# A change to a kernel

A Trainium2 kernel in Tile. Each change is traced through the code before it is run; then its result is given, and at the end why.

## The inputs

From the reference program:

~~~python
D_MODEL = 2048
BATCH = 1
SEQ = 256
DEPTH = 2
HEAD_DIM = 128
MIX_WIDTH = 2048
Q_BLOCK = 128
ROPE_THETA = 10000.0
EPS = 1e-6
MASKED = -1e30
FORCED = 1e9
NSA_HEADS = 8
NSA_KV_GROUPS = 2
NSA_CMP_LEN = 32
NSA_CMP_STRIDE = 16
NSA_CMP_HIDDEN = 256
NSA_SEL_LEN = 64
NSA_SEL_TOPN = 16
NSA_WINDOW = 512
DIFF_HEADS = 4
DIFF_QK_DIM = 64
DIFF_V_DIM = 128
DSA_HEADS = 12
DSA_KV_HEADS = 4
IDX_HEADS = 16
IDX_DIM = 64
DSA_TOPK_MAX = 256
MEM_HEADS = 4
MEM_LEN = 256
EVEN_SPLITS = (
    NSA_HEADS * HEAD_DIM,
    6 * NSA_KV_GROUPS * HEAD_DIM,
    NSA_HEADS * 3,
    NSA_HEADS * HEAD_DIM,
    DIFF_HEADS * 2 * DIFF_QK_DIM,
    DIFF_HEADS * 2 * DIFF_QK_DIM,
    DIFF_HEADS * DIFF_V_DIM,
    DIFF_HEADS * DIFF_V_DIM,
    MEM_HEADS * HEAD_DIM,
    MEM_HEADS * HEAD_DIM,
)
EVEN_IN = sum(EVEN_SPLITS)
ODD_IN = sum(ODD_SPLITS)
DEPTH_2 = 1
POOL_WIDTH = 1024
POOL_WINDOWS = (2, 4, 8, 16)
POOL_GROUPS = len(POOL_WINDOWS)
POOL_GROUP = POOL_WIDTH // POOL_GROUPS
def setup_inputs(seed=0):
    out = dict(first_inputs(seed))
    for name, value in second_inputs(seed + 1).items():
        if name != "x":
            out[name + "_2"] = value
    return out
def setup_inputs(seed=0):
    import zlib
    import numpy as np
    out = dict(_drawn_inputs(seed))
    spreads = {}
    factors = {'norm_gain': 3.049,
     'mem_norm_gain': 8.0,
     'mem_qk_gain': 8.0,
     'nsa_qk_gain': 8.0,
     'diff_qk_gain': 5.539,
     'diff_lambda': 7.103,
     'diff_subln_gain': 6.381,
     'dsa_qk_gain': 8.0,
     'g_mix_2': 4.806,
     'g_cross_2': 8.0,
     'g_mem_2': 8.0,
     'g_ffn_2': 64.0,
     'g_final_2': 7.839}
    for name, (base, spread) in spreads.items():
        noise = np.random.default_rng([zlib.crc32(name.encode()), seed]).standard_normal(out[name].shape)
        drawn = base * np.exp(spread * noise) if base else spread * noise
        out[name] = __import__('jax').numpy.asarray(drawn.astype(out[name].dtype))
    for name, factor in factors.items():
        out[name] = (out[name] * factor).astype(out[name].dtype)
    return out
~~~

## The kernel

This version passes the check below. Parts that the changes do not touch are left out, as marked.

~~~python
from collections import deque
from contextlib import ExitStack
import numpy as np
import concourse.bass as bass
import concourse.tile as tile
from concourse import mybir
from concourse._compat import with_exitstack
F32 = mybir.dt.float32
F32R = mybir.dt.float32r
BF = mybir.dt.bfloat16
I32 = mybir.dt.int32
U32 = mybir.dt.uint32
# ... lines 13 to 18 left out
D = 2048
# ... lines 20 to 24 left out
def _const_layout():
# ... lines 26 to 28 left out
    off, o = {}, 0
    for n, w in items:
        off[n] = (o, w)
        o += w
    return off, o
C_OFF, C_TOT = _const_layout()
def _constants():
# ... lines 36 to 75 left out
    for g, w in enumerate(WINDOWS):
# ... lines 77 to 80 left out
class Piece:
    def __init__(self, gen):
        self.gen, self.wait, self.turn = gen, (), 0
# ... lines 84 to 86 left out
class Flow:
    WINDOW = 4
    def __init__(self):
        self.side = deque()
        self.turn = 0
        self.rate = 3
    def add(self, gen):
        p = Piece(gen)
        self.side.append(p)
        return p
    def pump(self, n=None):
        ready = []
        for p in self.side:
            if p.ready():
                ready.append(p)
                if len(ready) == self.WINDOW:
                    break
        ready.sort(key=lambda p: p.turn)
        for p in ready[:self.rate if n is None else n]:
            self.turn += 1
            p.turn = self.turn
# ... lines 108 to 113 left out
    def need(self, *pieces):
        while not all(p.done for p in pieces):
            assert self.pump(), "side work waits for work that is not there"
        return pieces[0].value if len(pieces) == 1 else [p.value for p in pieces]
@with_exitstack
def stack_kernel(ctx: ExitStack, tc: tile.TileContext, io):
# ... lines 120 to 123 left out
    hp = ctx.enter_context(tc.tile_pool(name="hp", bufs=8))
    W = {"pool": ctx.enter_context(tc.tile_pool(name="wp", bufs=1)), "raw": 4, "hi": 2, "lo": 2}
    lay = ctx.enter_context(ExitStack())
    lc = lay.enter_context(tc.tile_pool(name="lc", bufs=1))
    gp = lc.tile([128, 7, KT], F32, name="gp")
    nc.sync.dma_start(gp, io["gains_p"])
    ident = cp.tile([128, 128], F32, name="ident")
    cst = lc.tile([128, C_OFF["dmul"][0] - 128], F32, name="cst")
# ... lines 132 to 134 left out
    identb = lc.tile([128, 128], BF, name="identb")
    causb = lc.tile([128, 128], BF, name="causb")
    ones = lc.tile([128, 1], F32, name="ones")
# ... lines 138 to 140 left out
    mg = lc.tile([128, 4], F32, name="mg")
    mgain = lc.tile([128, 2], F32, name="mgain")
    def load_consts():
        nc.sync.dma_start(ident, io["consts"][:, :128])
        nc.sync.dma_start(mg, io["mem_gain_p"])
        nc.sync.dma_start(cst, io["consts"][:, 128:C_OFF["dmul"][0]])
# ... lines 147 to 153 left out
    def raw_block(src, pool=None):
        n = src.shape[1]
        if pool is None:
            raw = W["pool"].tile([128, 1024], F32, name="wr", bufs=W["raw"])[:, :n]
        else:
            raw = pool.tile([128, 1024], F32, name="hT")
        nc.sync.dma_start(raw, src)
        return raw
    def split_block(src, lo_eng=None, pool=None, into=None):
        n = src.shape[1]
        raw = raw_block(src, pool)
        hi = into[0] if into else W["pool"].tile([128, 1024], F32R, name="wh", bufs=W["hi"])[:, :n]
        nc.scalar.activation(hi, raw, AF.Copy)
        lo = into[1] if into else W["pool"].tile([128, 1024], F32R, name="wl", bufs=W["lo"])[:, :n]
        (lo_eng or nc.vector).tensor_tensor(lo, raw, hi.bitcast(F32), op=OP.subtract)
        return hi, lo
    ring = [0]
    def new_pair(pool=None):
        if pool is None:
            ring[0] += 1
            pool = hp if (ring[0] - 1) % 13 < 8 else W["yp"]
        return pool.tile([128, 2, 2, 256], F32R, name="hT")
# ... lines 176 to 180 left out
    def split_T(t, src, gain):
        if gain is None:
# ... lines 183 to 188 left out
    def row_scale(A, tot, bank):
        A.rstd = sp.tile([128, 2], F32, name="rstd", bufs=3)
        power_rstd(A.rstd, tot, 1.0 / D)
        pt = bank()
        for tb in range(2):
            nc.tensor.transpose(pt[:, tb * 128:(tb + 1) * 128],
                                A.rstd[:, tb:tb + 1].to_broadcast([128, 128]), ident)
        A.bc = sp.tile([128, 256], F32, name="rbc", bufs=2)
        nc.vector.tensor_copy(A.bc, pt[:, :256])
    class Acts:
        def __init__(self, gsel, pair=new_pair):
# ... lines 200 to 203 left out
        def new(self):
            if len(self.T) % 2 == 0:
                self.two = self.pair()
            self.T.append(self.two[:, len(self.T) % 2])
# ... lines 208 to 221 left out
        for tb in range(2):
# ... lines 223 to 228 left out
    def proj_N(blks, T, psum, order=None):
        P = [psum.tile([128, 512], F32, name="pp") for _ in range(2)]
        order = order or range(len(blks))
        for i, b in enumerate(order):
            hi, lo = split_block(blks[b])
            for part in range(2):
                for j in range(2):
                    h = T[2 * b + j]
                    w = slice(j * 512, (j + 1) * 512)
                    for tb in range(2):
                        t = slice(tb * 128, (tb + 1) * 128)
                        if part == 0:
                            mm(P[tb], h[:, 0, t], hi[:, w], i == 0 and j == 0, False)
                            mm(P[tb], h[:, 1, t], hi[:, w], False, False)
                        else:
                            mm(P[tb], h[:, 0, t], lo[:, w], False, i == len(blks) - 1 and j == 1)
            fl.pump()
        return P
    def proj_T(blks, T, psum, bc, dst):
        out = []
        for u in range(2):
            P = [psum.tile([128, 512], F32, name="pp") for _ in range(2)]
            for b in range(4):
                hi, lo = split_block(blks[4 * u + b])
                for part in range(2):
                    for j in range(4):
                        k = 4 * b + j
                        for c in range(2):
                            w = slice(j * 256 + c * 128, j * 256 + (c + 1) * 128)
                            if part == 0:
                                mm(P[c], hi[:, w], T[k].rearrange("p s t -> p (s t)"), k == 0, False)
                            else:
                                mm(P[c][:, :256], lo[:, w], T[k][:, 0, :], False, k == KT - 1)
# ... lines 262 to 266 left out
            nc.gpsimd.tensor_tensor(o, o, bc[:, None, :].to_broadcast([128, 2, 256]), op=OP.mult)
            out.append(o)
        return out
    def proj_small(src, n, hT, bank):
        hi, lo = [], []
# ... lines 272 to 274 left out
        while k < KT:
            m = min(per, KT - k)
            hi, lo = split_block(src[:, k * n:(k + m) * n])
            for j in range(m):
                w = slice(j * n, (j + 1) * n)
                mm(P, hi[:, w], hT[k][:, 0, :], k == 0, False)
                mm(P, hi[:, w], hT[k][:, 1, :], False, False)
                mm(P, lo[:, w], hT[k][:, 0, :], False, k == KT - 1)
                k += 1
        return P
    def blocks(name, c):
        a = io[name]
        return [a[c, b] for b in range(a.shape[1])]
    def warm_up(bank):
        wa = lc.tile([128, 512], BF, name="wa")
        nc.vector.memset(wa, 0.0)
        wb = lc.tile([128, 1], F32, name="wb")
        nc.scalar.activation(wb, ones, AF.Copy)
        ps = bank()
        for _ in range(12):
            mm(ps, wa[:, :128], wa, True, True)
    with lay:
        W["yp"] = lay.enter_context(tc.tile_pool(name="yp", bufs=5))
# ... lines 298 to 300 left out
        def bank(n=None):
            t = sd.tile([128, 512], F32, name="sd")
            return t if n is None else t.rearrange("p (a b) -> p a b", a=n)
# ... lines 304 to 312 left out
        def evac_N(P, rstd, name="raw"):
            out = []
            for tb in range(2):
                r = t2(name)
                nc.scalar.activation(r, P[tb], AF.Copy, scale=rstd[:, tb:tb + 1])
                out.append(r)
            return out
        def head_rms(raw, nh, dim):
            ss = lc.tile([128, 8], F32, name="hss", bufs=4)
# ... lines 322 to 324 left out
            r = lc.tile([128, 8], F32, name="hr", bufs=4)
            power_rstd(r[:, :nh], ss[:, :nh], 1.0 / dim)
            return r
        def rope(out, raw, cg, sg, nh, dim):
# ... lines 329 to 332 left out
            nc.gpsimd.tensor_tensor(t1, raw, cg[:, None, :].to_broadcast([p, nh, dim]), op=OP.mult)
            nc.vector.tensor_tensor(ta[:, :, :half], raw[:, :, half:],
                                    sg[:, None, :half].to_broadcast([p, nh, half]), op=OP.mult)
            nc.vector.tensor_tensor(ta[:, :, half:], raw[:, :, :half],
                                    sg[:, None, half:].to_broadcast([p, nh, half]), op=OP.mult)
            nc.gpsimd.tensor_tensor(out, t1, ta, op=OP.add)
        def gain_tables(cg, sg, cos, sin, gain, nt, dim):
            p = cos.shape[0]
            half = dim // 2
            g = gain[:p, None, :].to_broadcast([p, nt, dim])
# ... lines 343 to 345 left out
        def transpose4(dst, src, nt, scale=None):
# ... lines 347 to 349 left out
            if scale is None:
# ... lines 351 to 353 left out
        def softmax_rows(S, n, W, sc, mult=None):
            m = lc.tile([128, 2], F32, name="smm", bufs=4)
            nc.vector.tensor_reduce(m[:, :n], S[:, :n, :W], axis=AX.X, op=OP.max)
            nb = lc.tile([128, 2], F32, name="smb", bufs=4)
# ... lines 358 to 362 left out
            l = lc.tile([128, 2], F32, name="sml", bufs=4)
            for j in range(n):
                s = sc if isinstance(sc, float) else sc[:, j:j + 1]
                if mult is None:
# ... lines 367 to 372 left out
            rl = lc.tile([128, 2], F32, name="smr", bufs=4)
# ... lines 374 to 385 left out
        def g_attn_head(qs, ks, sc, masks, causal, mult=None):
            pT = t4("pT").rearrange("p (j s t) -> p j s t", j=2, s=2)
            for tb in range(2):
                W = 128 * (tb + 1) if causal else 256
                t = slice(tb * 128, (tb + 1) * 128)
                S = bank(2)
                for j in range(2):
                    mk = masks(tb) if masks else []
                    mm(S[:, j, :W], qs[j][:, t], ks[j][:, :W], j == 0, j == 1 and not mk)
                    for i, (off, m) in enumerate(mk):
                        mm(S[:, j, off:W], identb, m, False, j == 1 and i == len(mk) - 1)
# ... lines 397 to 413 left out
        def z_in(blks, A):
            out = []
            for z in proj_T(blks, A.T, pp, A.bc, lambda u: t2p("zr")):
# ... lines 417 to 419 left out
                out.append(th)
            return out
        class Mixed:
            def __init__(self, *order):
                self.order = order
                self.T, self.piece = [None] * KT, [None] * KT
            def put(self, k, src, gain=None):
                if k % 2 == 0:
                    self.two = new_pair()
                self.T[k] = self.two[:, k % 2]
# ... lines 430 to 444 left out
        def out_proj(name, Y, src, dst, nxt):
            for c in range(4):
                row = []
                for tb in range(2):
                    t = t2("xc")
                    nc.sync.dma_start(t, src[:, tb, c * 512:(c + 1) * 512])
                    row.append(t)
                P = proj_N(blocks(name, c), Y, pp, Y.order)
# ... lines 453 to 456 left out
        def g_prep(raw, dst, nh, dim, cg=None, sg=None, q_scale=None, rows_scale=False, scale=None, nt=4, rot=None):
            for tb in range(2):
# ... lines 459 to 465 left out
                if cg is not None or rows_scale:
                    src = t2("qro")
                    o3 = src[:, :nh * dim].rearrange("p (h d) -> p h d", h=nh)
                    if cg is not None:
                        rope(o3, r3, cg[:, tb, :], sg[:, tb, :], nh, dim)
                        r3 = o3
                    if rows_scale:
                        nc.gpsimd.tensor_tensor(o3, r3, r[:, :nh, None].to_broadcast([128, nh, dim]), op=OP.mult)
# ... lines 474 to 479 left out
        def mem_kv(layer, A, src=None):
# ... lines 481 to 485 left out
            pk = fl.add(g_prep(raw, kT, 4, 128, rows_scale=True, scale=mgain[:, layer:layer + 1]))
# ... lines 487 to 490 left out
            return kT, v, pk
        def mem_q(blks, A, mem):
            raw = evac_N(proj_N(blks, A.T, pp), A.rstd)
            qT = heads4("mqT")
            qs = lc.tile([128, 2, 4], F32, name="mqs", bufs=2)
# ... lines 496 to 498 left out
            kT, v, pk = mem
            def pair(hh):
                hs = (2 * hh, 2 * hh + 1)
                yield [pq, pk]
# ... lines 503 to 507 left out
        class FromT:
# ... lines 509 to 512 left out
            def load(self):
                if self.n < 8:
# ... lines 515 to 517 left out
                    self.xs.append(t)
                    self.n += 1
            def __getitem__(self, k):
                while len(self.A.T) <= k:
# ... lines 522 to 528 left out
                    if self.acc is None:
# ... lines 530 to 545 left out
        def layer0(la, xdst, nxt):
            M, X = Acts(MG), Acts(NG)
            mem0 = mem_kv(0, M, FromT(M, io["memT"], load_consts))
            xt = FromT(X, io["xT"])
            pe = la.tile([128, 2, 32], F32, name="pe")
            nc.sync.dma_start(pe, io["cmp_pe"])
            w2 = la.tile([128, 2, 2, 128], F32, name="w2")
            nc.sync.dma_start(w2, io["cmp_w2"])
            rows = t2("rows")
            nc.sync.dma_start(rows, io["rows"][:, :512].to_broadcast([128, 512]))
            rows2 = t2("rows")
            nc.sync.dma_start(rows2, io["rows"][:, 512:1024].to_broadcast([128, 512]))
# ... lines 558 to 581 left out
            lm = lc.tile([128, 4], F32, name="lm", bufs=1)
# ... lines 583 to 594 left out
            for kv, rawT in enumerate(proj_T(W_(2), X.T, pp, X.bc, lambda u: t2p("rawT"))):
# ... lines 596 to 598 left out
                for u in range(2):
                    for g in range(2):
                        nc.vector.tensor_tensor(
                            b[:, 16 * u:16 * u + 16, g, :15], r4[:, :, g, u:u + 15],
                            pe[:, kv, 16 * u:16 * u + 16, None].to_broadcast([128, 16, 15]), op=OP.add)
                blk.append(b)
            kcT = la.tile([128, 2, 15], F32, name="kcT")
            vc = la.tile([15, 2, 128], F32, name="vc")
            def compress(kv):
                ph = bank()[:, :256]
                for i in range(8):
                    w = raw_block(io["cmp_w1"][kv, i])
# ... lines 611 to 613 left out
                    for _ in range(3):
# ... lines 615 to 638 left out
                ss = lc.tile([128, 8], F32, name="hss", bufs=4)
# ... lines 640 to 642 left out
                r = lc.tile([128, 8], F32, name="hr", bufs=4)
# ... lines 644 to 646 left out
                nc.gpsimd.tensor_tensor(ko, ko, r[:15, :2, None].to_broadcast([15, 2, 128]), op=OP.mult)
# ... lines 648 to 654 left out
            def kv_sw(c, nm):
                P = proj_N(W_(c), X.T, pp)
                kT[nm], vv[nm] = t2p("kT" + nm), t2p("v" + nm)
                raw = [t2("raw") for _ in range(2)]
# ... lines 659 to 681 left out
            def g_diff(tb):
                yield dP
                W = 128 * (tb + 1)
                t = slice(tb * 128, (tb + 1) * 128)
                o = t2("don").rearrange("p (h d) -> p h d", h=4)
                for hp2 in range(2):
                    ps, rls = [], []
                    for j in range(2):
# ... lines 690 to 696 left out
                        ps.append(p)
                        rls.append(rl)
# ... lines 699 to 722 left out
                nc.vector.tensor_tensor(o, o, r[:, :4, None].to_broadcast([128, 4, 128]), op=OP.mult)
                nc.gpsimd.tensor_tensor(o, o, subg[:, None, :].to_broadcast([128, 4, 128]), op=OP.mult)
# ... lines 725 to 727 left out
            def g_gates(Pg):
# ... lines 729 to 731 left out
                for tb in range(2):
                    pt = bank(4)
                    nc.tensor.transpose(pt[:, 0, :24], gT[:, tb * 128:(tb + 1) * 128], ident[:24, :24])
                    zg = lc.tile([128, 24], F32, name="zg", bufs=2)
# ... lines 736 to 738 left out
            def g_cprob(wait):
                yield wait
                cm = con("cmpmask").rearrange("p (t c) -> p t c", t=2)
                for tb in range(2):
# ... lines 743 to 748 left out
                    nc.vector.tensor_tensor(s, pc3, cm[:, tb, None, :].to_broadcast([128, 8, 15]), op=OP.add)
                    m = lc.tile([128, 8], F32, name="cm", bufs=2)
                    nc.vector.tensor_reduce(m, s, axis=AX.X, op=OP.max)
                    nc.vector.tensor_scalar(m, m, -1e20, None, op0=OP.max)
                    nc.vector.tensor_tensor(s, s, m[:, :, None].to_broadcast([128, 8, 15]), op=OP.subtract)
                    nc.vector.tensor_tensor(s, s, qsc[:, tb, :, None].to_broadcast([128, 8, 15]), op=OP.mult)
# ... lines 755 to 760 left out
                    nc.vector.tensor_tensor(s, s, m[:, :, None].to_broadcast([128, 8, 15]), op=OP.mult)
                    yield
            def g_nsa_head(h, wait):
# ... lines 764 to 766 left out
                for tb in range(2):
                    W = 128 * (tb + 1)
                    t = slice(tb * 128, (tb + 1) * 128)
                    S = bank(2)
                    for j, nm in enumerate(("s", "w")):
# ... lines 772 to 774 left out
                    sc = lc.tile([128, 2], F32, name="nsc", bufs=4)
                    nc.vector.tensor_copy(sc, qsc[:, tb, h:h + 1].to_broadcast([128, 2]))
# ... lines 777 to 783 left out
            def g_nsa_out(h0, pc, heads):
# ... lines 785 to 793 left out
                for hj in range(2):
# ... lines 795 to 797 left out
                    for j, nm in enumerate(("s", "w")):
# ... lines 799 to 805 left out
            def g_zb(zb, on):
                ys = []
                for tb in range(2):
# ... lines 809 to 814 left out
                    ys.append(th)
# ... lines 816 to 835 left out
            gP = fl.add(g_gates(proj_small(io["w_ag"], 24, X.T, bank)))
            nsa_q(1)
            pc = fl.add(g_cprob(cP + qP + [gP]))
            nos = []
            for h0 in range(0, 8, 2):
                hd = [fl.add(g_nsa_head(h, [kP["s"], kP["w"], gP, qP[h // 4]])) for h in (h0, h0 + 1)]
                nos.append(fl.add(g_nsa_out(h0, pc, hd)))
# ... lines 843 to 851 left out
            out_proj("w_out0", Y, io["x"], xdst, nxt)
            return mem1
        def layer1(la, X, mem1, xsrc, xdst, nxt):
            rstd, rbc = X.rstd, X.bc
            rows = t2("rows")
            nc.sync.dma_start(rows[:, :256], io["rows"][:, R_DSA:R_DSA + 256].to_broadcast([128, 256]))
# ... lines 858 to 862 left out
            for o in (0, 128):
# ... lines 864 to 866 left out
                tabs.append((cg, sg))
# ... lines 868 to 870 left out
            def index_q(c):
                raw = evac_N(proj_N(W_(c), X.T, pp), rstd)
                iqT.append(heads4("iqT"))
                iP.append(fl.add(g_prep(raw, iqT[c], 8, 64, c64, s64)))
# ... lines 875 to 897 left out
            iP.append(fl.add(g_index_k(proj_small(io["w_ik"], 80, X.T, bank))))
            index_q(1)
            selb = la.tile([128, 2, 256], BF, name="selb")
            def g_index(tb):
                yield iP
                t = slice(tb * 128, (tb + 1) * 128)
                W = 128 * (tb + 1)
                acc = la.tile([128, 256], F32, name="acc", bufs=2)
                for hh in range(8):
                    Ss = []
                    for j in range(2):
# ... lines 909 to 911 left out
                        Ss.append(S)
# ... lines 913 to 923 left out
                m8 = lc.tile([128, 8], F32, name="m8", bufs=2)
# ... lines 925 to 966 left out
        def mixer(ap2, X, xsrc, xdst, X2, nxt):
            rstd = X.rstd
            posi = lc.tile([128, 2], I32, name="posi", bufs=1)
            nc.sync.dma_start(posi, io["pos"])
            posf = lc.tile([128, 2], F32, name="posf", bufs=1)
            nc.vector.tensor_copy(posf, posi)
            ang = lc.tile([128, 2, 16], F32, name="ang", bufs=1)
# ... lines 974 to 976 left out
            for f, shift in ((0, 0.25), (1, 0.0)):
                kk = lc.tile([128, 2, 16], F32, name="angk", bufs=2)
                rr = lc.tile([128, 2, 16], F32, name="angr", bufs=2)
# ... lines 980 to 991 left out
            nc.sync.dma_start(dmul, io["consts"][:, o:o + 512].rearrange("p (t s) -> p t s", t=2))
# ... lines 993 to 995 left out
            nc.sync.dma_start(psc, io["pool_scale"])
            Y = Mixed(4, 5, 6, 7, 0, 1, 2, 3)
            def part_rope(raw, tb):
# ... lines 999 to 1001 left out
                cb = cs[:, tb, 0, None, :].to_broadcast([128, 4, 16])
                sb = cs[:, tb, 1, None, :].to_broadcast([128, 4, 16])
                for u in range(2):
                    nc.vector.tensor_tensor(a[:, :, 16 * u:16 * u + 16], r3[:, :, 16 * u:16 * u + 16], cb, op=OP.mult)
# ... lines 1006 to 1036 left out
            def pool_in(c):
                pv = evac_N(proj_N(W_(c), X.T, pp), rstd, "dv")
                return pv, raw_block(io["w_pool"][c])
            def g_pool(g, pv, wpl):
                bm = t2p("bm")
                o = C_OFF["pool"][0] + g * 512
                nc.sync.dma_start(bm, io["consts"][:, o:o + 512].rearrange("p (s t) -> p s t", s=2))
# ... lines 1044 to 1076 left out
            FromT(M2, io["mem2T"]).scale()
# ... lines 1078 to 1099 left out
        xd0, xd1 = io["xd0"], io["xd1"]
        X1, XM, XC, XP = Acts(NGM0), Acts(GMIX), Acts(GCROSS), Acts(GFFN, lambda: new_pair(hp))
        with tc.tile_pool(name="ap0", bufs=1) as ap0:
            mem1 = layer0(ap0, xd0, X1)
        with tc.tile_pool(name="ap1", bufs=1) as ap1:
            layer1(ap1, X1, mem1, xd0, xd1, XM)
        with tc.tile_pool(name="ap2", bufs=1) as ap2:
            mixer(ap2, XM, xd1, xd0, XC, XP)
        hT, rbc = XP.T, XP.bc
    peer(nc, tc, io, xd1, hT, rbc, hp, sp, W, ident, mm, split_block, proj_T, blocks, power_rstd, new_pair)
ND = 4
NC = 128 - ND
FIRST = (0, 76)
SECOND = (26, 103)
def peer(nc, tc, io, xd, hT, rbc, hp, sp, W, ident, mm, split_block, proj_T, blocks, power_rstd, new_pair):
    cd = io["cd"]
    with ExitStack() as es:
        pk = es.enter_context(tc.tile_pool(name="pk", bufs=1, reuse_waits="tile"))
# ... lines 1118 to 1128 left out
        nc.sync.dma_start(iota, io["consts"][:, o:o + 128])
        sk = carve(256).rearrange("p (a k) -> p a k", a=2)
        nc.sync.dma_start(sk, io["sub_keys"])
        eT = pk.tile([128, 2, 256], F32, name="eT")
        gP = pk.tile([128, 3, 256], F32, name="gP")
        iob = pk.tile([128, 128], BF, name="iob")
        ust = pk.tile([128, 128], BF, name="ust")
        oneb = pk.tile([128, 1], BF, name="oneb")
        row = pk.tile([128, 1], F32, name="row")
        posi = pk.tile([128, NC], I32, name="posi")
        more = pk.tile([1, 4], F32, name="more")
        flag = pk.tile([1, 1], I32, name="flag")
# ... lines 1141 to 1145 left out
        with ExitStack() as pu_stack:
# ... lines 1147 to 1150 left out
            for c in range(4):
                for q in proj_T(blocks("w_pq", c), hT, pu, rbc,
                                lambda u: carve(512).rearrange("p (j t) -> p j t", j=2)):
                    qT += [q[:, 0, :], q[:, 1, :]]
            stiles = [carve(512).rearrange("p (h k) -> p h k", h=4) for _ in range(4)]
            s2 = [carve(128) for _ in range(2)]
            cands = [carve(256) for _ in range(4)]
            v12 = [[carve(128).rearrange("p (h k) -> p h k", h=8) for _ in range(2)] for _ in range(2)]
            i12 = [[carve(128).rearrange("p (h k) -> p h k", h=8) for _ in range(2)] for _ in range(2)]
            f12 = [[carve(128).rearrange("p (h k) -> p h k", h=8) for _ in range(2)] for _ in range(2)]
            scv = [carve(128).rearrange("p (h k) -> p h k", h=8) for _ in range(2)]
            sci = [carve(128).rearrange("p (h k) -> p h k", h=8) for _ in range(2)]
            c12 = [[carve(128).rearrange("p (h k) -> p h k", h=8) for _ in range(2)] for _ in range(2)]
            e12 = [[carve(128).rearrange("p (h k) -> p h k", h=8) for _ in range(3)] for _ in range(2)]
            oh = [carve(1024).rearrange("p (h k i) -> p h k i", h=4, k=16) for _ in range(2)]
            gt = [carve(16) for _ in range(2)]
            gb = [carve(128).bitcast(BF).rearrange("p (a k) -> p a k", a=2) for _ in range(2)]
            gr = [carve(128) for _ in range(2)]
# ... lines 1169 to 1177 left out
            def topk_steps():
                n = 0
                for tb in range(2):
                    t = slice(tb * 128, (tb + 1) * 128)
                    for hg in range(2):
                        st = []
                        for a in range(2):
# ... lines 1185 to 1189 left out
                            st.append(s)
                        n += 1
                        for h in range(4):
# ... lines 1193 to 1196 left out
                            nc.gpsimd.tensor_tensor(
                                cd_.rearrange("p (i j) -> p i j", i=16),
                                v12[tb][0][:, hh, :, None].to_broadcast([128, 16, 16]),
                                v12[tb][1][:, hh, None, :].to_broadcast([128, 16, 16]), op=OP.add)
# ... lines 1201 to 1208 left out
                    io16 = iota[:, None, None, :16].to_broadcast([128, 4, 16, 16])
                    for a in range(2):
                        for hg in range(2):
                            hs = slice(4 * hg, 4 * hg + 4)
                            w = oh[hg]
                            nc.vector.tensor_tensor(w, c12[tb][a][:, hs, :, None].to_broadcast([128, 4, 16, 16]), io16,
                                                    op=OP.is_equal)
                            nc.gpsimd.tensor_tensor(w, w, f12[tb][a][:, hs, None, :].to_broadcast([128, 4, 16, 16]),
# ... lines 1217 to 1220 left out
                    nc.vector.tensor_tensor(gate, scv[tb], scv[tb][:, :, 0:1].to_broadcast([128, 8, 16]), op=OP.subtract)
# ... lines 1222 to 1225 left out
                    nc.vector.tensor_tensor(gate, gate, den[:, 8:, None].to_broadcast([128, 8, 16]), op=OP.mult)
# ... lines 1227 to 1229 left out
                    nc.vector.tensor_copy(eT[:, :, t], pt[:, :2, :])
                    g0, r = gb[tb], gr[tb]
                    nc.vector.tensor_copy(g0[:, 0, :], pt[:, 2, :])
                    nc.vector.tensor_copy(gP[:, 0, t], g0[:, 0, :])
                    nc.vector.tensor_tensor(r, pt[:, 2, :], gP[:, 0, t], op=OP.subtract)
                    yield
                    nc.vector.tensor_copy(g0[:, 1, :], r)
                    nc.vector.tensor_copy(gP[:, 1, t], g0[:, 1, :])
                    nc.vector.tensor_tensor(gP[:, 2, t], r, gP[:, 1, t], op=OP.subtract)
                    yield
            def u_block(e2, nt, pool_lo, pool_end=True):
                end = nc.gpsimd if pool_end else nc.vector
                P = pu.tile([128, 512], F32, name="pp")
                for b in range(2):
                    hi, lo = split_block(io["w_u"][e2, b], nc.gpsimd if pool_lo and b else None)
                    for j in range(8):
                        k = 8 * b + j
                        mm(P, hi[:, j * 128:(j + 1) * 128], hT[k].rearrange("p s t -> p (s t)"), k == 0, False)
                    for j in range(8):
                        k = 8 * b + j
                        mm(P[:, :256], lo[:, j * 128:(j + 1) * 128], hT[k][:, 0, :], False, k == KT - 1)
                a = pk.tile([128, 256], F32, name="ua", bufs=2)
# ... lines 1252 to 1263 left out
            while not done:
                u_block(n0, 0, True)
                n0 += 1
                for _ in range(per):
# ... lines 1268 to 1274 left out
            def g_quad(q4, n):
                ps = pq.tile([128, 4, 128], F32, name="pq")
                for u in range(4):
                    t = 4 * q4 + u
                    w = pk.tile([128, 4, 128], BF, name="oh", bufs=3)
                    nc.vector.tensor_scalar(w[:, 0, :], iob, eT[:, 0, t:t + 1], None, op0=OP.is_equal)
                    for a in range(3):
                        nc.vector.tensor_scalar(w[:, 1 + a, :], iob, eT[:, 1, t:t + 1], gP[:, a, t:t + 1],
                                                op0=OP.is_equal, op1=OP.mult)
                    for a in range(3):
                        mm(ps[:, u, :], w[:, 0, :], w[:, 1 + a, :], u == 0 and a == 0, u == 3 and a == 2)
                    mm(cnt[:, t // 128, :], w[:, 0, :], w[:, 1, :], t == 0, t == 255)
                t4 = slice(4 * q4, 4 * q4 + 4)
                v = ps.rearrange("p t e -> p e t")
                nc.vector.tensor_tensor(C[:, :n, t4], C[:, :n, t4], v[:, :n], op=OP.mult)
                if n < 128:
                    nc.scalar.activation(C[:, n:, t4], v[:, n:], AF.Copy)
            def places():
                tmp = W["pool"].tile([128, 1024], F32, name="wr", bufs=W["raw"])
                M = tmp[:, :256].bitcast(BF).rearrange("p (c e) -> p c e", c=4)
                T = tmp[:, 256:512].bitcast(BF).rearrange("p (c e) -> p c e", c=4)
                X = tmp[:, 512:1024].rearrange("p (c e) -> p c e", c=4)
                e = slice(0, NC)
                nc.vector.tensor_scalar(X[:, :2, e], cnt[:, :, e], 0.0, None, op0=OP.is_gt)
                nc.vector.tensor_tensor(M[:, 1, e], X[:, 0, e], X[:, 1, e], op=OP.mult)
                nc.vector.tensor_tensor(M[:, 0, e], X[:, 0, e], M[:, 1, e], op=OP.subtract)
                nc.vector.tensor_tensor(M[:, 2, e], X[:, 1, e], M[:, 1, e], op=OP.subtract)
                nc.vector.tensor_tensor(X[:, 2, e], X[:, 0, e], M[:, 2, e], op=OP.add)
                nc.vector.tensor_scalar(M[:, 3, e], X[:, 2, e], -1.0, 1.0, op0=OP.mult, op1=OP.add)
                pt = pq.tile([128, 4, 128], F32, name="pq")
                for c in range(4):
                    mm(pt[:NC, 0, c:c + 1], M[:, c, e], oneb, c == 0, c == 3)
                nc.vector.tensor_copy(T[:NC], pt[:NC, 0, :4, None].to_broadcast([NC, 4, 128]))
                ps = pq.tile([128, 4, 128], F32, name="pq")
                for c in range(4):
                    mm(ps[:, c, e], ust, M[:, c, e], c == 0, False)
                    for d in range(c):
                        mm(ps[:, c, e], T[:NC, d, :], oneb[:NC].to_broadcast([NC, NC]), False, False)
                    mm(ps[:, c, e], T[:NC, c, :], ust[:NC, e], False, c == 3)
                nc.vector.tensor_tensor(X[:, :, e], M[:, :, e], ps[:, :, e], op=OP.mult)
                at = tmp[:, 256:256 + NC]
                nc.vector.tensor_reduce(at, X[:, :, e].rearrange("p c e -> p e c"), axis=AX.X, op=OP.add)
                nc.vector.tensor_copy(posi, at)
                nc.vector.tensor_scalar(more[:, 0:1], ps[:1, 1, 0:1], -1.0, 128.0 * SECOND[0], op0=OP.mult, op1=OP.add)
                nc.vector.tensor_scalar(more[:, 1:2], ps[:1, 2, 0:1], -128.0 * FIRST[1], None, op0=OP.add)
                nc.vector.tensor_scalar(more[:, 2:3], ps[:1, 3, 0:1], -128.0 * SECOND[1], None, op0=OP.add)
                nc.vector.tensor_reduce(more[:, 3:4], more[:, 0:3], axis=AX.X, op=OP.max)
                nc.vector.tensor_scalar(flag, more[:, 3:4], 0.0, None, op0=OP.is_gt)
            sent = [0]
            def send(e2):
                i = nc.gpsimd.indirect_dma_start(cd, bass.IndirectOffsetOnAxis(posi[:, e2:e2 + 1], 0), C[:, e2, :],
                                                 None).ins
                tc.declare_no_dep(i, group="rows", reason="every row has a place of its own")
                tc.add_to_no_dep_group("rows", i)
                sent[0] += 1
            q4, q_end = 0, 98
            for e2 in range(n0, 128):
                u_block(e2, 4 * q4, False, q4 < 64)
                while q4 < 64 and q4 * (q_end - n0) < 64 * (e2 + 1 - n0):
                    g_quad(q4, e2 + 1)
                    q4 += 1
                    if q4 == 64:
                        places()
                if q4 == 64:
                    for _ in range(6):
                        if sent[0] < min(e2, NC):
                            send(sent[0])
            while sent[0] < NC:
                send(sent[0])
            assert q4 == 64
        py_pool = es.enter_context(tc.tile_pool(name="py", bufs=1, space=PSUM, reuse_waits="tile"))
        py = [[None] * 4 for _ in range(2)]
        for d in (2, 3, 0, 1):
            for tb in range(2):
                py[tb][d] = py_pool.tile([128, 512], F32, name=f"py{tb}{d}")
        def halves(dst, src):
            nc.scalar.activation(dst[:, 0, :], src, AF.Copy)
            nc.vector.tensor_tensor(dst[:, 1, :], src, dst[:, 0, :].bitcast(F32), op=OP.subtract)
        def product(c2, b, hi, lo, tbs, first=False, off=0):
            for tb in tbs:
                t = slice(tb * 128 - off, (tb + 1) * 128 - off)
                for j in range(2):
                    o = py[tb][2 * b + j]
                    w = slice(j * 512, (j + 1) * 512)
                    mm(o, c2[:, 0, t], hi[:, w], first, False)
                    mm(o, c2[:, 1, t], hi[:, w], False, False)
            for tb in tbs:
# ... lines 1362 to 1383 stand in the diff
                product(c2, b, hi, lo, (0, 1), first=i == 0)
# ... lines 1385 to 1396 stand in the diff
                off = 128 * tbs[0]
                halves(c2[:, :, :128], c[:, off:off + 128])
            return c2, v, off
        def packed(j, tbs):
            c2, v, off = fetch(j, tbs)
# ... lines 1402 to 1441 stand in the diff
                    hi, lo = ws[c // 2]
                    w = slice(c % 2 * 512, (c % 2 + 1) * 512)
                    mm(py[tb][c], c2[:, 0, t], hi[:, w], False, False)
                    mm(py[tb][c], c2[:, 1, t], hi[:, w], False, False)
                    mm(py[tb][c], c2[:, 0, t], lo[:, w], False, i == 1)
                nc.vector.tensor_tensor(y[:, c, :], y[:, c, :], py[tb][c], op=OP.add)
                junk = sp.tile([128, 512], BF, name="junk", bufs=1)
                nc.scalar.activation(junk, y[:, c, :], AF.Square, accum_out=ss[:, c:c + 1])
            for c in (0, 2):
                nc.vector.tensor_tensor(y[:, c, :], y[:, c, :], g[:, c, :], op=OP.mult)
            tot = sp.tile([128, 2], F32, name="xtot", bufs=2)[:, :1]
            nc.vector.tensor_reduce(tot, ss, axis=AX.X, op=OP.add)
# ... lines 1454 to 1465 stand in the diff
        m, e = np.frexp(rest)
        c = float(np.ldexp(np.floor(np.ldexp(m, 9)), int(e) - 9))
        out.append(c)
        rest -= c
    out.append(float(np.float32(rest)))
    return out
def _blocks(w, cols, turned=()):
    w = np.asarray(w)
    def chunk(c, n):
        return w[:, c:c + n].reshape(-1, 1024 // n, 128, n).transpose(0, 2, 1, 3).reshape(-1, 128, 1024)
    return np.stack([np.concatenate([chunk(c, 256), chunk(c + 256, 256)]) if i in turned else chunk(c, 512)
                     for i, c in enumerate(cols)])
def _prep(inp):
    a = {}
    def rows(v):
        return np.ascontiguousarray(v.reshape(2, 128, D).transpose(1, 0, 2))
    def pk(v):
        return v.reshape(KT, 128).T
    def colsT(v):
        return v.T.reshape(4, 4, 128, 256).transpose(0, 2, 1, 3).reshape(4, 128, 1024)
    a["x"] = rows(inp["x"][0])
    a["xT"] = colsT(inp["x"][0])
    a["memT"] = colsT(inp["mem"][0])
    a["mem2T"] = colsT(inp["mem_2"][0])
    a["consts"] = _constants()
    a["gains_p"] = np.stack([pk(inp["norm_gain"][0]), pk(inp["norm_gain"][1]), pk(inp["mem_norm_gain"]),
                             pk(inp["g_mix_2"][0]), pk(inp["g_cross_2"][0]), pk(inp["g_mem_2"][0]),
                             pk(inp["g_ffn_2"][0])], 1)
    a["mem_gain_p"] = np.ascontiguousarray(inp["mem_qk_gain"].reshape(4, 128).T)
    a["rows"] = np.concatenate([inp["nsa_qk_gain"][0].ravel(), inp["diff_qk_gain"][0].ravel(),
                                inp["diff_subln_gain"][0].ravel(), inp["diff_lambda"][0].ravel(),
                                inp["dsa_qk_gain"][0].ravel()])[None]
    wm = inp["mem_w_kv"]
    a["w_mem"] = np.concatenate([_blocks(wm[0], (0, 512)), _blocks(wm[1], (0, 512))])
    a["w_cross"] = np.concatenate([_blocks(inp["w_ck_2"][0], (0,), (0,)), _blocks(inp["w_cv_2"][0], (0,)),
                                   _blocks(inp["w_cq_2"][0], (0,), (0,))])
    we = inp["even_w_in"][0]
    a["w_even"] = _blocks(we, (1536, 2048, 1024, 0, 512, 5656, 3608, 4120, 4632, 2584, 3096, 5144, 6168), (2, 9, 10, 12))
    a["w_ag"] = np.ascontiguousarray(we[:, 2560:2584].reshape(KT, 128, 24).transpose(1, 0, 2)).reshape(128, KT * 24)
    a["w_out0"] = _blocks(inp["w_out"][0], (0, 512, 1024, 1536))
    a["cmp_w1"] = np.ascontiguousarray(
        inp["nsa_cmp_w1"][0].reshape(2, 8, 4, 128, 256).transpose(0, 1, 3, 2, 4)).reshape(2, 8, 128, 1024)
    a["cmp_w2"] = np.ascontiguousarray(inp["nsa_cmp_w2"][0].reshape(2, 2, 128, 128).transpose(2, 0, 1, 3))
    a["cmp_pe"] = np.ascontiguousarray(inp["nsa_cmp_pos"][0].transpose(2, 0, 1))
    wo = inp["odd_w_in"][0]
    a["w_odd"] = _blocks(wo, (2560, 3072, 1536, 2048, 0, 512, 1024, 3664, 4176, 4688, 5200, 5712), (7, 8, 9, 11))
    a["w_ik"] = np.ascontiguousarray(wo[:, 3584:3664].reshape(KT, 128, 80).transpose(1, 0, 2)).reshape(128, KT * 80)
    a["w_out1"] = _blocks(inp["w_out"][1], (0, 512, 1024, 1536))
    a["w_in2"] = _blocks(inp["w_in_2"][0], range(0, 4096, 512))
    a["w_pool"] = np.ascontiguousarray(
        inp["w_pool_2"][0].reshape(2, 2, 2, 128, 256).transpose(0, 3, 1, 2, 4)).reshape(2, 128, 1024)
    a["pool_scale"] = np.ascontiguousarray(inp["pool_scale_2"][0].reshape(8, 128).T)
    a["pos"] = np.ascontiguousarray(inp["positions_2"][0].reshape(2, 128).T)
    a["w_out2"] = _blocks(inp["w_out_2"][0], (0, 512, 1024, 1536))
    a["w_co"] = _blocks(inp["w_co_2"][0], (0, 512, 1024, 1536))
    a["w_pq"] = _blocks(inp["w_pq_2"][0], (0, 512, 1024, 1536), range(4))
    a["sub_keys"] = np.ascontiguousarray(np.stack([inp["sub_keys_1_2"][0].T, inp["sub_keys_2_2"][0].T], 1))
    a["w_u"] = np.ascontiguousarray(
        inp["w_u_2"][0].reshape(128, 128, 2, 8, 128).transpose(1, 2, 4, 3, 0)).reshape(128, 2, 128, 1024)
    a["w_v"] = inp["w_v_2"][0].reshape(128, 128, D).transpose(1, 0, 2).reshape(128 * 128, D)
    a["g_final"] = inp["g_final_2"][None]
    return {k: np.ascontiguousarray(v) for k, v in a.items()}
def build(arrays):
    import concourse.bacc as bacc
    nc = bacc.Bacc("TRN2", target_bir_lowering=False, num_devices=1)
    io = {k: nc.dram_tensor(k, v.shape, mybir.dt.from_np(v.dtype), kind="ExternalInput").ap()
          for k, v in arrays.items()}
    for nm in ("xd0", "xd1"):
        io[nm] = nc.dram_tensor(nm, (128, 2, D), F32, kind="Internal").ap()
    io["cd"] = nc.dram_tensor("cd", (128 * NC, 257), F32, kind="Internal").ap()
    io["out"] = nc.dram_tensor("out_0_dram", (128, 2, D), F32, kind="ExternalOutput").ap()
    with tile.TileContext(nc, schedule_with_timeline_sim=True) as tc:
        stack_kernel(tc, io)
    return nc
def kernel(**inputs):
    from concourse.bass_utils import run_bass_kernel_spmd
    arrays = _prep({k: np.asarray(v) for k, v in inputs.items()})
    nc = build(arrays)
    r = run_bass_kernel_spmd(nc, [arrays], core_ids=[0])
    return r.results[0]["out_0_dram"].transpose(1, 0, 2).reshape(1, 256, D)
~~~

## The check

Each version is built for the chip and then run in the instruction-level simulator with its race detector on. The run must end, and the outputs must be finite and agree with the reference within bounds. A version can fail by a data race, a semaphore race, a deadlock, NaN or inf, wrong values, a read of memory that it has not written, or a refusal by the build. The simulator fills memory that was never written with NaN and refuses most reads of bytes that still belong to an earlier tile. Tile gives a tile its slot at its first write; tiles of one tag take their slots in the order in which the code first writes them, while other ready work may be reordered; a deadlock over slots is found when the kernel is built.

## Change 1, to the kernel above

~~~diff
--- before.py
+++ after.py
@@ -1362,22 +1362,33 @@
                 t = slice(tb * 128 - off, (tb + 1) * 128 - off)
                 for j in range(2):
                     mm(py[tb][2 * b + j], c2[:, 0, t], lo[:, j * 512:(j + 1) * 512], False, False)
+        turn = [0, 0]
         def split_half(v, b, into=None):
             src = v[:, b * 1024:(b + 1) * 1024]
-            hi = into[0] if into else W["pool"].tile([128, 1024], F32R, name="wh", bufs=W["hi"])
+            i = turn[0]
+            turn[0] += into is None
+            hi = into[0] if into else hp.tile([128, 1024], F32R, name="hT")
             nc.scalar.activation(hi, src, AF.Copy)
-            lo = into[1] if into else W["pool"].tile([128, 1024], F32R, name="wl", bufs=W["lo"])
+            if into:
+                lo = into[1]
+            elif i % 3 < 2:
+                lo = W["pool"].tile([128, 1024], F32R, name="wr", bufs=W["raw"])
+            else:
+                lo = W["pool"].tile([128, 1024], F32R, name="wl", bufs=W["lo"])
             nc.vector.tensor_tensor(lo, src, hi.bitcast(F32), op=OP.subtract)
             return hi, lo
-        two = [None, 0]
-        def pair_place():
-            if two[1] % 2 == 0:
-                two[0] = new_pair(hp)
-            two[1] += 1
-            return two[0][:, (two[1] - 1) % 2]
+        def c_place():
+            i = turn[1] % 4
+            turn[1] += 1
+            if i < 2:
+                return pk.tile([128, 2, 256], F32R, name="c2", tag=("eT", "gP")[i])
+            if i == 2:
+                two.append(hp.tile([128, 2, 2, 256], F32R, name="hT"))
+            return two[-1][:, i % 2]
+        two = []
         more_reg = nc.values_load(flag[0:1, 0:1], min_val=0, max_val=1)
         for i, e2 in enumerate(range(NC, 128)):
-            c2 = pk.tile([128, 2, 256], F32R, name="c2", tag=("eT", "gP")[i]) if i < 2 else pair_place()
+            c2 = c_place()
             halves(c2, C[:, e2, :256])
             for b in range(2):
                 hi, lo = split_block(io["w_v"][e2 * 128:(e2 + 1) * 128, b * 1024:(b + 1) * 1024])
@@ -1385,12 +1396,12 @@
         c_stack.close()
         vp = es.enter_context(tc.tile_pool(name="vp", bufs=1, reuse_waits="tile"))
         wide = io["w_v"]
-        def fetch(j, tbs):
+        def fetch(j, tbs, into=None):
             c = vp.tile([128, 257], F32, name="cb", bufs=8)
             nc.sync.dma_start(c, cd[j * 128:(j + 1) * 128, :])
-            v = vp.tile([128, 2048], F32, name="vb", bufs=8)
+            v = vp.tile([128, 2048], F32, name="vb", bufs=7)
             nc.gpsimd.indirect_dma_start(v, None, wide, bass.IndirectOffsetOnAxis(c[:, 256:257].bitcast(I32), 0))
-            c2, off = pair_place(), 0
+            c2, off = into or c_place(), 0
             if len(tbs) == 2:
                 halves(c2, c[:, :256])
             else:
@@ -1402,40 +1413,41 @@
             for b in range(2):
                 hi, lo = split_half(v, b)
                 product(c2, b, hi, lo, tbs, off=off)
+            return v
         def halves_of(j):
             return tuple(tb for tb, (a, z) in enumerate((FIRST, SECOND)) if a <= j < z)
         one = [j for j in range(NC) if len(halves_of(j)) == 1]
         both = [j for j in range(NC) if len(halves_of(j)) == 2]
         last_js, both = both[-2:], both[:-2]
-        order = []
+        order, both = both[:4], both[4:]
+        late = [xd[:, 0, :], xd[:, 1, :], io["g_final"].to_broadcast([128, D])]
         while one or both:
             if one and len(one) >= len(both):
                 order.append(one.pop(0))
             else:
                 order.append(both.pop(0))
-        xg = vp.tile([128, 3, D], F32, name="xg")
+        xg = [vp.tile([128, D], F32, name=f"xg{i}") for i in range(3)]
         for i, j in enumerate(order):
-            if i == len(order) - 12:
-                for tb in range(2):
-                    nc.sync.dma_start(xg[:, tb, :], xd[:, tb, :])
-                nc.sync.dma_start(xg[:, 2, :], io["g_final"].to_broadcast([128, D]))
-            if i == len(order) // 2:
-                with tc.If(more_reg, preferred_fallthrough_block=False):
-                    for r in range(NC):
-                        tbs = tuple(tb for tb in range(2) if tb not in halves_of(r))
-                        if tbs:
-                            packed(r, tbs)
-            packed(j, halves_of(j))
+            v = packed(j, halves_of(j))
+            if i >= len(order) - 12 and i % 2 == 0 and late:
+                k = 3 - len(late)
+                nc.gpsimd.tensor_copy(xg[k][:, :1], v[:, :1])
+                nc.sync.dma_start(xg[k], late.pop(0))
         last = []
         for i, j in enumerate(last_js):
-            c2, v, _ = fetch(j, (0, 1))
+            c2, v, _ = fetch(j, (0, 1), vp.tile([128, 2, 256], F32R, name="lc", bufs=2))
             last.append((c2, [split_half(v, b, [vp.tile([128, 1024], F32R, name="lw", bufs=8) for _ in range(2)])
                               for b in range(2)]))
-        g = xg[:, 2, :].rearrange("p (c n) -> p c n", c=4)
+        with tc.If(more_reg, preferred_fallthrough_block=False):
+            for r in range(NC):
+                tbs = tuple(tb for tb in range(2) if tb not in halves_of(r))
+                if tbs:
+                    packed(r, tbs)
+        g = xg[2].rearrange("p (c n) -> p c n", c=4)
         rs = []
         for tb in range(2):
             t = slice(tb * 128, (tb + 1) * 128)
-            y = xg[:, tb, :].rearrange("p (c n) -> p c n", c=4)
+            y = xg[tb].rearrange("p (c n) -> p c n", c=4)
             ss = sp.tile([128, 2, 4], F32, name="xss", bufs=5)[:, 0, :]
             for c in range(4):
                 for i, (c2, ws) in enumerate(last):
@@ -1454,12 +1466,12 @@
             rs.append(sp.tile([128, 2], F32, name="rstd", bufs=3)[:, :1])
             power_rstd(rs[tb], tot, 1.0 / D)
         for tb in range(2):
-            y = xg[:, tb, :].rearrange("p (c n) -> p c n", c=4)
+            y = xg[tb].rearrange("p (c n) -> p c n", c=4)
             for c in (0, 2):
                 nc.scalar.activation(y[:, c, :], y[:, c, :], AF.Copy, scale=rs[tb])
                 nc.vector.scalar_tensor_tensor(y[:, c + 1, :], y[:, c + 1, :], rs[tb], g[:, c + 1, :],
                                                op0=OP.mult, op1=OP.mult)
-                nc.sync.dma_start(io["out"][:, tb, c * 512:(c + 2) * 512], xg[:, tb, c * 512:(c + 2) * 512])
+                nc.sync.dma_start(io["out"][:, tb, c * 512:(c + 2) * 512], xg[tb][:, c * 512:(c + 2) * 512])
 def _two_pi():
     out, rest = [], 2.0 * np.pi
     for _ in range(3):
~~~

### Trace

1. Hunks in order.
   - `split_half`: hi moves from tag `wh` to an `hp` slot with tag `hT`. lo rotates over `wr`, `wr`, `wl`, counted by `turn[0]`.
   - `pair_place` becomes `c_place`, which rotates over `pk` tag `eT`, `pk` tag `gP`, and the two halves of an `hp` pair, counted by `turn[1]`.
   - `fetch` gains `into`, and `vb` goes from 8 slots to 7.
   - `packed` returns `v`. `order` starts with four blocks of `both`.
   - `xg` becomes three tiles `xg0..2`, each loaded late behind a one-column GpSimd copy.
   - The last two blocks take c2 from a new tag `lc` with bufs=2.
   - The `tc.If` moves from mid-loop to after the last fetches.
   - The epilogue indexes `xg[tb]` and `xg[2]`.

2. Do the new tenants of old tags fit?
   - An `hT` slot is [128,2,2,256] of 4 bytes, which is 4096 B per partition. The hi tile [128,1024] F32R is also 4096 B.
   - The `wr` and `wl` slots are [128,1024] at 4 bytes, the same as lo.
   - Tag `eT` holds [128,2,256] (2048 B) and `gP` holds [128,3,256] (3072 B); c2 needs 2048 B.
   - No tag grows.

3. `vp` space. `vb` falls by 8192 B. `xg` was 3*8192 B in one tile and is now three tiles of 8192 B. `lc` adds 2*2048 = 4096 B. The net is 4096 B less, so the build has room.

4. `c_place` by hand.
   - The ND loop has e2 = 124..127. Turn 0 takes `eT`, turn 1 takes `gP`, turn 2 appends an `hp` pair and returns half 0, and turn 3 returns half 1. That is the old assignment.
   - The name `two = []` is bound after the `def` but before the first call, so the closure resolves.
   - The first packed block, turn 4, takes `eT` again. Its slot holds the c2 of e2=124, whose readers are the products of that trip, all earlier in the code. The original `eT` readers in `g_quad` are earlier still, as `assert q4 == 64` precedes.
   - Turn 5 does the same with `gP`. Each new write needs only earlier reads.

5. Can the shared `hT` tag lock up? Take turns 2 and 3 of a cycle in the packed loop.
   - First writes come in the order pair P, hi a, hi b of the first block, then (P's second half) hi c, hi d.
   - P stays live across two blocks. At most P and four hi tiles are touched before P's last reader, which is five slots out of 8.
   - The next two blocks take four more hi tiles, whose slots free after their own products. No live tile waits on a later first write, so there is no cycle.
   - The tenants of `hp` when `peer` starts are the eight pairs of `XP`. Their readers are the `u_block` matmuls, all before the ND loop.

6. lo on `wr`. In the ND loop `split_block` takes `wr` for raw, and its readers are the Copy and the subtract of that call. Afterwards `split_half` calls 0 and 1 take `wr`, call 2 takes `wl`, call 3 takes `wr`. Each lo is last read by its `product`. Four and two slots suffice, as one block holds two lo tiles at most. The engine sequence is also legal: Copy on ScalarE, subtract on VectorE, SBUF only.

7. Is every block still summed once?
   - FIRST=(0,76) and SECOND=(26,103). Single-half blocks are 0..25 and 76..102, 26+27=53. Double ones are 26..75, 50 in number.
   - `last_js` is 74, 75, leaving 48. `order` begins as 26..29 and `both` keeps 44, so `order` ends at 4+44+53 = 101 entries. With the two last blocks that makes 103, blocks 0..102.
   - The conditional covers 0..25 for tb 1, 76..102 for tb 0, and 103..123 for both. Nothing is dropped or doubled.

8. Late loads. len-12 = 89. At i=89 the parity fails; i=90, 92, 94 give k = 0, 1, 2, and then `late` is empty. All three `xg` tiles are filled: xd half 0, xd half 1, g_final.
   - `nc.gpsimd.tensor_copy(xg[k][:, :1], v[:, :1])` reads `v`, F32 to F32 in SBUF, legal for GpSimd. `v` was gathered inside `packed`, and the copy is an extra accessor that the release waits for, so the slot is still its own.
   - The DMA `nc.sync.dma_start(xg[k], ...)` then overwrites column 0. Is this write-after-write ordered? Both are accesses of one tile, so a wait is generated, and the DMA covers all 2048 columns. Column 0 ends with the right data.

9. Could that copy stall a queue into a cycle? On GpSimd it follows the gather of the same j and waits for that gather and for C's old readers under `xg`. On SP the `xg` DMA waits for the copy, and the next `cb` load may stand behind it. Gather j+1 needs that `cb`. The chain runs cb j, gather j, copy, xg DMA, cb j+1, gather j+1, always forward.

10. Reuse of C's memory by `vp`. `c_stack.close()` precedes the pool, and the first write to `xg` is now a GpSimd write in place of a DMA. C's last readers are `send` and `halves(c2, C[:, e2, :256])`, earlier accesses that reuse must wait for. The printed order leaves no read of C after the close.

11. `fetch(j, (0, 1), vp.tile(...))` with `into or c_place()`. `into` is a tile object, used as true. Its truth method is not printed; an ordinary object is true. Two `lc` tiles for two blocks; eight `lw` for 2*2*2 splits. `turn[0] += into is None` adds 0 for these. Slices `c2[:, 0, t]` with t up to 256 fit [128,2,256].

12. The moved conditional. Before it, turn[1] = 4+101 = 105, and 105 % 4 = 1. Inside, the first block takes `gP` and the next a fresh `hp` pair, so no half of an outer pair is used across the boundary. After it, nothing calls `c_place`.
   - Tiles of `vp` held across it are `lw`, `lc` and `xg`, whose tags the body never allocates. The body uses `cb`, `vb`, `hT`, `wr`, `wl`, `eT` and `gP`, whose outer holders finish with products placed before it. No slot inside waits for work placed after it.

13. PSUM. Inside, `product` runs with first=False onto the py banks; after it the final groups add with False, and the stop flag falls at the last i==1 matmul. VectorE reads `py[tb][c]` after that. The start flag at e2=124 remains the only one per bank, so the `has_written` bits stay set, as the Trainium skill's PSUM page describes for accumulation. Sum order changes only rounding.

14. Epilogue. `xg[tb].rearrange("p (c n) -> p c n", c=4)` gives [128,4,512]. The output slice `xg[tb][:, c*512:(c+2)*512]` is 1024 columns against 1024. y is the old xd half, g the gain.

15. Weighing. No fault followed from the printed lines. The riskiest new access is the one-column copy into `xg[k]` followed by the overwriting load, closed by `nc.sync.dma_start(xg[k], late.pop(0))` on the same tile. Next is the mixed `hT` rotation around the conditional, closed by the count 105 % 4 = 1 and eight slots. What remains open is the builder's handling of `into or` and of slots inside the conditional. The forecast is a pass.

Verdict before the run: it passes the check (chance of passing: 86 in 100).

### Result

The version passed the check. It also gave the right result on a Trainium2 chip.

## Why change 1 passed

A near version deadlocked:

~~~text
DeadlockException: Deadlock detected!
Tile vb_27066 (needed by I-27063, BassTileConditionalBlock from kernel.py::1438) is waiting for a slot of tag 'vb' (without tag= or offset=, a tile's tag is its name) of pool 'vp' (bufs=10); only 3 of that tag's slots are held (by xg_27057, xg_27059, xg_27061), but this control-flow block can't start until as many are free as its body uses.
If the tiles on a line above must be live at the same time, raise bufs= for their tag or give some of them another tag.
  line 1552, in kernel: nc = build(arrays)
  line 1546, in build: with tile.TileContext(nc, schedule_with_timeline_sim=True) as tc:
~~~

From that version to this one:

~~~diff
--- before.py
+++ after.py
@@ -1398,7 +1398,7 @@
         wide = io["w_v"]
         def fetch(j, tbs, into=None):
-            c = vp.tile([128, 257], F32, name="cb", bufs=11)
+            c = vp.tile([128, 257], F32, name="cb", bufs=8)
             nc.sync.dma_start(c, cd[j * 128:(j + 1) * 128, :])
-            v = vp.tile([128, 2048], F32, name="vb", bufs=10)
+            v = vp.tile([128, 2048], F32, name="vb", bufs=7)
             nc.gpsimd.indirect_dma_start(v, None, wide, bass.IndirectOffsetOnAxis(c[:, 256:257].bitcast(I32), 0))
             c2, off = into or c_place(), 0
@@ -1414,4 +1414,5 @@
                 hi, lo = split_half(v, b)
                 product(c2, b, hi, lo, tbs, off=off)
+            return v
         def halves_of(j):
             return tuple(tb for tb, (a, z) in enumerate((FIRST, SECOND)) if a <= j < z)
@@ -1420,4 +1421,5 @@
         last_js, both = both[-2:], both[:-2]
         order, both = both[:4], both[4:]
+        late = [xd[:, 0, :], xd[:, 1, :], io["g_final"].to_broadcast([128, D])]
         while one or both:
             if one and len(one) >= len(both):
@@ -1425,6 +1427,11 @@
             else:
                 order.append(both.pop(0))
-        for j in order:
-            packed(j, halves_of(j))
+        xg = [vp.tile([128, D], F32, name=f"xg{i}") for i in range(3)]
+        for i, j in enumerate(order):
+            v = packed(j, halves_of(j))
+            if i >= len(order) - 12 and i % 2 == 0 and late:
+                k = 3 - len(late)
+                nc.gpsimd.tensor_copy(xg[k][:, :1], v[:, :1])
+                nc.sync.dma_start(xg[k], late.pop(0))
         last = []
         for i, j in enumerate(last_js):
@@ -1432,8 +1439,4 @@
             last.append((c2, [split_half(v, b, [vp.tile([128, 1024], F32R, name="lw", bufs=8) for _ in range(2)])
                               for b in range(2)]))
-        xg = []
-        for src in (xd[:, 0, :], xd[:, 1, :], io["g_final"].to_broadcast([128, D])):
-            xg.append(vp.tile([128, D], F32, name="xg", tag="vb", bufs=10))
-            nc.sync.dma_start(xg[-1], src)
         with tc.If(more_reg, preferred_fallthrough_block=False):
             for r in range(NC):
~~~

The likeliest break is the moved `tc.If`. The rule comes from the message: a control-flow block cannot start until as many slots of a tag are free as its body uses for tiles first written in it.

The body calls `packed` for 26+27+21 = 74 blocks, so it uses every `vb` slot. In the near version the three `xg` tiles were made with `tag="vb", bufs=10`. Their readers are the final sums, placed after the conditional. Three slots stay held and seven are free, while the body needs ten. The block waits for readers that come after it, which is the message's "only 3 of that tag's slots are held (by xg_27057, xg_27059, xg_27061)".

Here `xg = [vp.tile([128, D], F32, name=f"xg{i}") for i in range(3)]` gives each tile a tag of its own. The seven `vb` slots are then held only by gathers whose last readers, `split_half` and the one-column copy, stand before the block. The other tiles of `vp` held across it, `lc` and `lw`, also have tags that the body never takes. The bytes balance: 10*8192 = 7*8192 + 3*8192.

The near version found its deadlock while building, so it gave no program for a chip.

The trace in hindsight. Step 12 decided it: it lists `lw`, `lc` and `xg` as held across the block, "whose tags the body never allocates", and finds the outer holders of the body's tags finished before it. It does not state the message's stronger rule, that all the slots the body uses for tiles first written in it must be free before it starts, and step 15 ranks the `hT` rotation around the conditional second, behind the one-column copy, and leaves slots inside the conditional open. Recounted: 53 single blocks, 50 double, 101 in `order`, loads at i = 90, 92 and 94, 105 % 4 = 1, and 4096 B less in `vp`. Two reasons are loose, though the conclusions stand. Step 5 names only the `u_block` matmuls as readers of the `XP` pairs, while `proj_T` on `w_pq` reads them too, also before the ND loop. Step 12 says that the outer holders of `cb` and `vb` finish with products, while they finish with `halves`, the gather, `split_half` and the one-column copy; the products of the last two blocks stand after the conditional and read only `lc` and `lw`. The pass settles both open doubts, `into or c_place()` and slots inside the conditional. Step 11 rested on a guess about a tile's truth value.

To carry over. When a conditional block moves or a tile's tag changes, list every tile first written before the block and read after it that the body does not use, and check that they leave each tag as many slots as the body uses.
